# A change to a kernel

A Trainium2 kernel in raw Bass. Each change is traced through the code before it is run; then its result is given, and at the end why.

## The inputs

From the reference program:

~~~python
D_MODEL = 1024
BATCH = 1
SEQ = 1024
DEPTH = 1
N_HEADS = 8
HEAD_DIM = 64
N_KV_HEADS = 2
GROUP = N_HEADS // N_KV_HEADS
ATTN_WIDTH = N_HEADS * HEAD_DIM
KV_WIDTH = 2 * N_KV_HEADS * HEAD_DIM
N_NSA_BRANCHES = 3
CMP_BLOCK = 32
CMP_STRIDE = 16
CMP_HIDDEN = 64
SEL_BLOCK = 64
SEL_TOP_N = 16
WINDOW = 512
Q_BLOCK = 128
POOL_GROUPS = 4
POOL_GROUP_DIM = 128
POOL_WIDTH = POOL_GROUPS * POOL_GROUP_DIM
POOL_WINDOWS = (2, 4, 8, 16)
N_MIXERS = 2
D_FF = 4 * D_MODEL
IN_WIDTH = ATTN_WIDTH + N_NSA_BRANCHES * KV_WIDTH + N_NSA_BRANCHES * N_HEADS + POOL_WIDTH + N_MIXERS * D_MODEL
EPS = 1e-6
NEG = -1e30
FORCE = 1e6
kernel_name = "nsa_pool_gated_hybrid"
_drawn_inputs = setup_inputs
def setup_inputs(seed: int = 0) -> dict:
    key = jax.random.key(seed)
    ks = jax.random.split(key, 16)
    def nrm(k, shape, fan_in):
        return jax.random.normal(k, shape, jnp.float32) * (fan_in ** -0.5)
    def gain(k, shape):
        return 1.0 + 0.02 * jax.random.normal(k, shape, jnp.float32)
    return {
        "x": jax.random.normal(ks[0], (BATCH, SEQ, D_MODEL), jnp.float32),
        "norm1_g": gain(ks[1], (DEPTH, D_MODEL)),
        "w_in": nrm(ks[2], (DEPTH, D_MODEL, IN_WIDTH), D_MODEL),
        "cmp_pe": 0.02 * jax.random.normal(ks[3], (DEPTH, 2, CMP_BLOCK, HEAD_DIM), jnp.float32),
        "cmp_w1": nrm(ks[4], (DEPTH, 2, CMP_BLOCK, HEAD_DIM, CMP_HIDDEN), CMP_BLOCK * HEAD_DIM),
        "cmp_w2": nrm(ks[5], (DEPTH, 2, CMP_HIDDEN, HEAD_DIM), CMP_HIDDEN),
        "w_attn_proj": nrm(ks[6], (DEPTH, ATTN_WIDTH, D_MODEL), ATTN_WIDTH),
        "w_pool": nrm(ks[7], (DEPTH, POOL_GROUPS, POOL_GROUP_DIM, POOL_GROUP_DIM), POOL_GROUP_DIM),
        "pool_scale": gain(ks[8], (DEPTH, POOL_WIDTH)),
        "w_pool_proj": nrm(ks[9], (DEPTH, POOL_WIDTH, D_MODEL), POOL_WIDTH),
        "w_out": nrm(ks[10], (DEPTH, D_MODEL, D_MODEL), D_MODEL),
        "norm2_g": gain(ks[11], (DEPTH, D_MODEL)),
        "w_ff1": nrm(ks[12], (DEPTH, D_MODEL, D_FF), D_MODEL),
        "w_ff2": nrm(ks[13], (DEPTH, D_FF, D_MODEL), D_FF),
        "final_g": gain(ks[14], (D_MODEL,)),
    }
def setup_inputs(seed=0):
    import zlib
    import numpy as np
    out = dict(_drawn_inputs(seed))
    spreads = {}
    factors = {'norm1_g': 4.742,
     'cmp_pe': 200.0,
     'pool_scale': 18.338,
     'norm2_g': 13.312,
     'final_g': 23.653}
    for name, (base, spread) in spreads.items():
        noise = np.random.default_rng([zlib.crc32(name.encode()), seed]).standard_normal(out[name].shape)
        drawn = base * np.exp(spread * noise) if base else spread * noise
        out[name] = __import__('jax').numpy.asarray(drawn.astype(out[name].dtype))
    for name, factor in factors.items():
        out[name] = (out[name] * factor).astype(out[name].dtype)
    return out
~~~

## The kernel

This version passes the check below. Parts that the changes do not touch are left out, as marked.

~~~python
import concourse.bass as bass
from concourse import mybir
from contextlib import ExitStack
def hybrid_trunk(nc, x, norm1_g, w_in, cmp_pe, cmp_w1, cmp_w2, w_attn_proj, w_pool, pool_scale,
                 w_pool_proj, w_out, norm2_g, w_ff1, w_ff2, final_g, out):
    f32 = mybir.dt.float32
    f32r = mybir.dt.float32r
    ALU = mybir.AluOpType
    ACT = mybir.ActivationFunctionType
    P = 128
    S, D = x.shape[1], x.shape[2]
    KT = D // P
    TT = S // P
    HALF = 512
    FF = w_ff1.shape[2]
    HEADS, HD, GROUPS = 8, 64, 2
    GR = HEADS // GROUPS
# ... lines 18 to 27 left out
    U_POOL, U_GATE, U_KC, U_VC, U_KS, U_VS, U_KW, U_VW, U_Q = 0, 4, 5, 6, 7, 8, 9, 10, 11
    N1 = 15
    NZ = N1
# ... lines 31 to 33 left out
    ROUNDS = FF // D
# ... lines 35 to 47 left out
    with ctx:
        def sem(name):
            return ctx.enter_context(nc.semaphore(name))
# ... lines 51 to 58 left out
        def place(name, shape, dt=f32):
            off = cursor[0]
            cursor[0] += size_of(shape)
            assert cursor[0] <= END, (name, cursor[0] - END)
            return nc.alloc_sbuf_tensor_at(name, shape, dt, offset=off)
        wraw = place("wraw", [P, 2, KT, P])
        whi = place("whi", [P, 2, KT, P], f32r)
        wlo = place("wlo", [P, 2, KT, P], f32r)
        ahi = place("ahi", [P, KT, S], f32r)
# ... lines 68 to 75 stand in the diff
        rms = place("rms", [P, TT])
        rstd = place("rstd", [P, TT])
        gates = place("gates", [P, TT, HEADS, 3])
        cvalid = place("cvalid", [P, 1])
        mx = place("mx", [P, 2, GR, 3])
        nb = place("nb", [P, 2, GR, 3])
# ... lines 82 to 119 left out
        cursor[0] = REGION
        xt = place("xt", [P, TT, D])
        after_x = cursor[0]
        cw1 = place("cw1", [P, 2, CBLOCK // 2, HD])
        cw2 = place("cw2", [HD, 2, 2 * HD])
        pet = place("pet", [CBLOCK // 2, 2, 2 * HD])
# ... lines 126 to 134 stand in the diff
        tB = place("tB", [P, PAD + S])
        icnt = place("icnt", [P, 4, PAD])
        wp = place("wp", [P, 4, P])
        gate_t = place("gate_t", [P, TT * NG])
        assert cursor[0] <= after_x
        cursor[0] = STAGE
# ... lines 141 to 158 left out
        xr = place("xr", [P, 2, D])
# ... lines 160 to 178 left out
        gfb = place("gfb", [P, D])
        sqo = place("sqo", [P, D])
        ost = place("ost", [P, 2, D])
        psU = ctx.enter_context(nc.psum_tensor("psU", [P, 4, HALF], f32))
        psX = ctx.enter_context(nc.psum_tensor("psX", [P, 4, HALF], f32))
        psS0 = psU[:, 0:2, :].rearrange("p b n -> p (b n)")
        psS1 = psU[:, 2:4, :].rearrange("p b n -> p (b n)")
        proj = nc.dram_tensor("proj_scratch", [N1 * P, S], f32).ap()
        oscr = nc.dram_tensor("attn_scratch", [HEADS * HD, S], f32).ap()
        zscr = nc.dram_tensor("gate_scratch", [2 * D, S], f32).ap()
        x_in = [sem(f"x_in{t}") for t in range(TT)]
        const_in, gain_t, gain_ready = sem("const_in"), sem("gain_t"), sem("gain_ready")
        w_raw = [sem("w_raw0"), sem("w_raw1")]
        w_hi, w_lo = sem("w_hi"), sem("w_lo")
        u_done = sem("u_done")
        ev = [sem("ev0"), sem("ev1")]
# ... lines 195 to 201 stand in the diff
        icnt_ready, pad_ready = sem("icnt_ready"), sem("pad_ready")
        st_z = [sem("st_z0"), sem("st_z1")]
        cw_in, kc_in, vc_in = sem("cw_in"), sem("kc_in"), sem("vc_in")
        misc, misc_ev = sem("misc"), sem("misc_ev")
        k_hi, v_hi, gate_tanh = sem("k_hi"), sem("v_hi"), sem("gate_tanh")
# ... lines 207 to 220 left out
        res = [sem("res0"), sem("res1")]
        relu = [sem("relu0"), sem("relu1")]
        h2_hi, h2_lo = sem("h2_hi"), sem("h2_lo")
        sq_sum, ms_done, r2_ready, mul_r2 = sem("sq_sum"), sem("ms_done"), sem("r2_ready"), sem("mul_r2")
        rsq_ready, hid_hi, hid_lo = sem("rsq_ready"), sem("hid_hi"), sem("hid_lo")
# ... lines 226 to 231 stand in the diff
        def proj_col(n):
            return O_POOL + P * n if n < U_GATE else O_GATE if n == U_GATE else O_GATE - 6 * P + P * (n - U_KC) if n < U_Q \
                else P * (n - U_Q)
        first_block = [0]
        for g, i in ITER:
            first_block.append(first_block[-1] + len(blocks(i)))
        def chunk(it, r):
            b = blocks(ITER[it][1])
            lo, hi = [round(len(b) * c / GR) for c in (r, r + 1)]
            return [(first_block[it] + k, k, *b[k]) for k in range(lo, hi)]
# ... lines 242 to 256 left out
        def fin_bank(t):
            return (psU if t >= 6 else psX)[:, 2 * (t % 2):2 * (t % 2) + 2].rearrange("p b n -> p (b n)")
        block = ctx.enter_context(nc.Block())
        @block.sync
        def _(sp):
            def load(n, src, slot):
# ... lines 263 to 272 stand in the diff
                sp.dma_start(xt[:, t, :], x[0, t * P:(t + 1) * P, :]).then_inc(x_in[t], 16)
            sp.dma_start(wraw[:, 1], w_in_u[:, :, bass.ds(proj_col(1), P)]).then_inc(w_raw[1], 16)
            sp.dma_start(cw1[:], cmp_w1[0].rearrange("b (j l) d h -> (l d) b j h", l=2)).then_inc(cw_in, 16)
            sp.dma_start(cw2[:, :, 0:HD], cmp_w2[0].rearrange("b h e -> h b e")).then_inc(cw_in, 16)
            sp.dma_start(cw2[:, :, HD:], cmp_w2[0].rearrange("b h e -> h b e")).then_inc(cw_in, 16)
            sp.dma_start(pet[:], cmp_pe[0].rearrange("b (j l) d -> j b (l d)", l=2)).then_inc(cw_in, 16)
            def load_unit(n):
                if n < N1:
                    load(n, w_in_u[:, :, bass.ds(proj_col(n), P)], n % 2)
                elif n < N3:
                    q = n - NZ
                    load(n, w_in_u[:, :, bass.ds(O_MERGE + (q % 2) * D + (q // 2) * P, P)], n % 2)
                else:
                    load_ab(n, n % 2, n - N3)
            def load_parts(n, slot, low, high):
                sp.wait_ge(w_hi, n - 1)
                sp.wait_ge(w_lo, n - 1)
                sp.dma_start(wraw[:, slot, 0:4], low).then_inc(w_raw[slot], 16)
                sp.dma_start(wraw[:, slot, 4:8], high).then_inc(w_raw[slot], 16)
            def load_ab(n, slot, m):
                load_parts(n, slot, w_ap_u[:, :, bass.ds(P * m, P)], w_pp_u[:, :, bass.ds(P * m, P)])
            def rows(unit):
                sp.wait_ge(st_proj[unit % 2], 16 * (unit // 2 + 1))
                return proj[unit * P:(unit + 1) * P, :]
            def load_shifted(dst, unit, s):
                src = rows(unit).rearrange("(g d) t -> d g t", d=HD)
                sp.dma_start(dst[0:HD], src).then_inc(s, 16)
                sp.dma_start(dst[HD:P, :, 0:S - 1], src[:, :, 1:S]).then_inc(s, 16)
            def load_twice(dst, unit, s):
                src = rows(unit).rearrange("(g d) t -> d g t", d=HD)
                for side in range(2):
                    sp.dma_start(dst[side * HD:(side + 1) * HD], src).then_inc(s, 16)
            def load_q(it):
# ... lines 306 to 308 left out
                src = proj[U_Q * P + g * GR * HD:U_Q * P + (g + 1) * GR * HD, i * P:(i + 1) * P]
                for side in range(2):
                    sp.dma_start(qraw[side * HD:(side + 1) * HD, it % 2], src.rearrange("(r d) t -> d r t", d=HD)) \
# ... lines 312 to 314 left out
            for n in range(N1):
# ... lines 316 to 318 left out
                if n == U_GATE:
                    for unit in range(4):
                        src = rows(unit)
# ... lines 322 to 339 left out
                if n == 12:
                    sp.wait_ge(misc, N_MISC)
                    load_twice(ldA, U_KW, kw_in)
                    for unit in (U_Q, U_Q + 1):
                        src = rows(unit)
# ... lines 345 to 380 left out
            def load_x(t, peeled, slot):
                if not peeled:
                    sp.wait_ge(xr_t, t - 1)
                sp.dma_start(xr[:, slot], x[0, bass.ds(P * t, P), :]).then_inc(xr_in[slot], 16)
# ... lines 385 to 413 left out
            def load_up(r):
                with sp.Fori(0, KT // 2) as j:
                    for u in range(2):
                        load(N5 + u + 2 * j + 2 * KT * r, w_ff1_u[:, :, bass.ds(D * r + P * 2 * j + P * u, P)], (N5 + u) % 2)
# ... lines 418 to 427 left out
            for i in range(HALVES):
                m = i % KT
                load(NL + i, w_ff2_u[:, KT * (ROUNDS - 1):KT * ROUNDS, m * P:(m + 1) * P], (NL + i) % 2)
                if i == 3:
                    sp.wait_ge(u_done, 2 * NL)
                    sp.dma_start(gfb[:], final_g.partition_broadcast(P)).then_inc(gf_in, 16)
# ... lines 434 to 440 left out
        def _(pool):
# ... lines 442 to 446 left out
            link(pool.memset(ident[:], 0.0))
            link(pool.affine_select(out=ident[:], in_=ident[:], compare_op=ALU.not_equal, fill=1.0, base=0,
                                    pattern=[[-1, P]], channel_multiplier=1))
            pool.memset(ones[:], 1.0)
            link(pool.memset(qscale[:], 1.0))
            for j in range(4):
                for side in range(2):
# ... lines 454 to 465 stand in the diff
                      allow_small_or_imprecise_dtypes=True)
            link(pool.iota(TC[:], pattern=[[-P, TT], [CSTRIDE, CP]], base=CBLOCK - 1, channel_multiplier=-1,
                           allow_small_or_imprecise_dtypes=True))
            pool.affine_select(out=T1[:], in_=T1[:], compare_op=ALU.is_ge, fill=NEG, base=S - P,
                               pattern=[[-1, S]], channel_multiplier=1)
            link(pool.affine_select(out=TW[:], in_=TW[:], compare_op=ALU.is_ge, fill=NEG, base=WIN_TILES * P,
                                    pattern=[[-1, (WIN_TILES + 1) * P]], channel_multiplier=1))
            link(pool.affine_select(out=TC[:], in_=TC[:], compare_op=ALU.is_ge, fill=NEG, base=-(CBLOCK - 1),
                                    pattern=[[P, TT], [-CSTRIDE, CP]], channel_multiplier=1))
            link(pool.affine_select(out=TW[:, 0:P], in_=TW[:, 0:P], compare_op=ALU.is_gt, fill=NEG, base=0,
                                    pattern=[[1, P]], channel_multiplier=-1))
            link(pool.memset(TC[:, :, NCMP:CP], NEG))
# ... lines 478 to 483 stand in the diff
            link(pool.iota(icnt[:], pattern=[[0, 4], [1, PAD]], base=1, channel_multiplier=0,
                           allow_small_or_imprecise_dtypes=True))
            for k in range(4):
                last = pool.tensor_scalar(icnt[:, k], icnt[:, k], float(2 ** (k + 1)), None, ALU.min)
            last.then_inc(pad_ready, 1)
            pool.memset(chid[:, :, :, NCMP:CP], 0.0).then_inc(consts, 1)
            for n in range(NZ + 2, N3):
                pool.wait_ge(w_hi, n + 1)
                pool.wait_ge(w_lo, n)
                nc.gpsimd.tensor_tensor(wlo[:, n % 2], wraw[:, n % 2], whi[:, n % 2].bitcast(f32), ALU.subtract).then_inc(w_lo, 1)
            for m in range(KT):
                for h in range(2):
# ... lines 496 to 498 left out
                    if m == 0:
                        pool.tensor_tensor(sqa[:, h * HALF:(h + 1) * HALF], xs, xs, ALU.mult).then_inc(sq_sum, 1)
                    else:
                        link(pool.tensor_tensor(sqt[:], xs, xs, ALU.mult))
# ... lines 503 to 507 left out
        def _(act):
            def split_hi(n, slot, raw_count, first=False):
                act.wait_ge(w_raw[slot], raw_count)
                if not first:
                    act.wait_ge(u_done, 2 * (n - 1))
                nc.scalar.activation(whi[:, slot], wraw[:, slot], ACT.Copy).then_inc(w_hi, 1)
            def root(t):
# ... lines 515 to 522 stand in the diff
                    act.wait_ge(ss_ready, t)
                nc.scalar.activation(sqj[:], xt[:, t, :], ACT.Square, accum_out=ssum[:, t:t + 1]).then_inc(ss_ready, 1)
                if t >= 1:
# ... lines 526 to 535 stand in the diff
                if reuse is not None:
# ... lines 537 to 543 stand in the diff
                step[0] = s
                act.wait_ge(misc, s)
            def gelu_tanh_of(b):
                act.wait_ge(gelu_arg, b + 1)
                nc.scalar.activation(cz[:, 0:GROUPS * NCMP], cv[:, 0:GROUPS * NCMP], ACT.Tanh, scale=GELU_C).then_inc(gelu_tanh, 1)
            def value_hi(s, vt, q):
                act.wait_ge(misc, s)
                ps = psX[:, (s - 1) % 4].rearrange("p (t g d) -> p t g d", t=4, g=GROUPS)
                nc.scalar.activation(vt[:, 4 * q:4 * q + 4, :, 0:HD], ps, ACT.Copy).then_inc(v_hi, 1)
            def key_hi(dst, src, s):
                act.wait_ge(s, 32)
                nc.scalar.activation(dst[:], src[:], ACT.Copy).then_inc(k_hi, 1)
            def query_hi(it):
# ... lines 557 to 559 left out
                nc.scalar.activation(qh[:, it % 2], qraw[:, it % 2], ACT.Copy).then_inc(q_hi, 1)
            for n in range(N1):
# ... lines 562 to 565 left out
                evac_proj(n, n % 2, slice(n, n + 1), 16 * (n // 2) if n >= 2 else None)
# ... lines 567 to 574 left out
                if n == 12:
                    act.wait_ge(misc, 17)
                    nc.scalar.activation(gate_t[:], psX[:, 16 % 4, 0:TT * NG], ACT.Tanh, scale=0.5).then_inc(gate_tanh, 1)
# ... lines 578 to 581 left out
            def exponentials(it, r, k):
                g, i = ITER[it]
                lo, hi = branch_cols(i)[k]
                if k == 0:
                    act.wait_ge(nb_ready, it * GR + r + 1)
                nc.scalar.activation(PB[it % 2][:, r, lo:hi], PB[it % 2][:, r, lo:hi], ACT.Exp,
                                     scale=2.0 ** -(g * GR + r + 1), bias=nb[:, it % 2, r, k:k + 1],
                                     accum_out=esum[:, it % 2, r, k:k + 1]).then_inc(exp_done, 1)
            def prob_hi(B, kind):
# ... lines 591 to 594 left out
                nc.scalar.activation(pth[0:rows, B % 2], psX[0:rows, B % 2], ACT.Copy).then_inc(pt_hi, 1)
            def out_half(it):
# ... lines 597 to 599 left out
                nc.scalar.activation(otmp[:], psX[HD:P, 2], ACT.Copy).then_inc(o_half, 1)
            def gate_hi(q, h):
# ... lines 602 to 604 left out
                nc.scalar.activation(zst[:, h], psX[:, 3], ACT.Tanh, scale=0.5).then_inc(z_ready, 1)
# ... lines 606 to 629 left out
            def part_hi(dst, src):
                nc.scalar.activation(dst, src, ACT.Copy).then_inc(yo_hi, 1)
# ... lines 632 to 642 left out
            def mixed(n, slot, m, t_slot, need, tile):
                split_hi(n + 1, (slot + 1) % 2, need)
                act.wait_ge(xr_t, m + 1)
                nc.scalar.activation(xT[:, 0:4, bass.ds(P * m, P)],
                                     psX[:, 2 * t_slot].rearrange("p (k t) -> p k t", k=4), ACT.Copy).then_inc(xT_a, 1)
                for h in range(2):
                    act.wait_ge(c_sum, 2 * m + h + 1)
                    nc.scalar.activation(ahi[:, bass.ds(m, 1), h * HALF:(h + 1) * HALF], ct[:, h:h + 1], ACT.Copy,
# ... lines 651 to 655 left out
            def out_evac(m):
                for h in range(2):
                    act.wait_ge(res[h], m + 1)
                    nc.scalar.activation(h2hi[:, bass.ds(m, 1), h * HALF:(h + 1) * HALF], xT[:, bass.ds(m, 1), h * HALF:(h + 1) * HALF],
                                         ACT.Copy, scale=g2[:, bass.ds(m, 1)]).then_inc(h2_hi, 1)
# ... lines 661 to 665 left out
            def up_evac(n, u, s, t):
                for h in range(2):
                    act.wait_ge(u_done, 2 * n + h + 1)
                    nc.scalar.activation(rel[:, h], psU[:, 2 * u + h], ACT.Relu).then_inc(relu[h], 1)
                for h in range(2):
                    act.wait_ge(rsq_ready, s + h + 1)
                    nc.scalar.activation(ahi[:, bass.ds(t, 1), h * HALF:(h + 1) * HALF], rsq[:, h:h + 1], ACT.Copy).then_inc(hid_hi, 1)
# ... lines 673 to 694 left out
            for i in range(HALVES):
                if i + 1 < HALVES:
# ... lines 697 to 699 left out
                    nc.scalar.activation(whi[:, n % 2], wraw[:, n % 2], ACT.Copy).then_inc(w_hi, 1)
# ... lines 701 to 709 left out
        def _(dve):
# ... lines 711 to 715 left out
            def split_lo(n, slot):
                dve.wait_ge(w_hi, n + 1)
                nc.vector.tensor_tensor(wlo[:, slot], wraw[:, slot], whi[:, slot].bitcast(f32), ALU.subtract).then_inc(w_lo, 1)
            def mean_sq(t):
                dve.wait_ge(ss_ready, t + 1)
                nc.vector.tensor_scalar(msq[:, t:t + 1], ssum[:, t:t + 1], 1.0 / D, EPS, ALU.mult, ALU.add).then_inc(ms_ready, 1)
            def normalize(t):
# ... lines 723 to 739 stand in the diff
                if t + 1 < TT:
                    mean_sq(t + 1)
                normalize(t)
# ... lines 743 to 756 stand in the diff
                dve.wait_ge(misc, step[0])
                return psX[:, (step[0] - 1) % 4]
            def pool_mix(k):
                cur, bufs = up[:, k], [tA, tB]
                for d in range(k + 1):
# ... lines 762 to 765 left out
                nc.vector.tensor_tensor(dst[:, PAD:2 * PAD], cur[:, PAD:2 * PAD], icnt[:, k], ALU.mult)
                link(nc.vector.tensor_scalar(dst[:, 2 * PAD:], cur[:, 2 * PAD:], 2.0 ** -(k + 1), None, ALU.mult))
                nc.vector.tensor_tensor(up[:, k, PAD:], dst[:, PAD:], up[:, k, PAD:], ALU.subtract).then_inc(pooled, 1)
                dve.wait_ge(pooled, k + 1)
            def take_y(s):
                k, h = s // 2, s % 2
                ps = wait_misc()
                nc.vector.tensor_scalar(yraw[:, k, h * HALF:(h + 1) * HALF], ps, psc[:, k:k + 1], None,
                                        ALU.mult).then_inc(misc_ev, 1)
            def value_lo(vt, q, count):
                ps = wait_misc().rearrange("p (t g d) -> p t g d", t=4, g=GROUPS)
                dve.wait_ge(v_hi, count)
                nc.vector.tensor_tensor(vt[:, 4 * q:4 * q + 4, :, HD:], ps, vt[:, 4 * q:4 * q + 4, :, 0:HD].bitcast(f32),
                                        ALU.subtract).then_inc(misc_ev, 1)
            def key_lo(b, dst, src):
                dve.wait_ge(k_hi, b + 1)
                nc.vector.tensor_tensor(dst[HD:P], src[HD:P], dst[HD:P].bitcast(f32), ALU.subtract).then_inc(k_ready, 1)
            n2 = GROUPS * NCMP
            def hidden(b):
                ps = wait_misc()
                link(nc.vector.tensor_scalar(cu[:, b, 0:n2], ps[0:HD, 0:n2], cb[:, b:b + 1], None, ALU.add))
                link(nc.vector.tensor_tensor(cv[:, 0:n2], cu[:, b, 0:n2], cu[:, b, 0:n2], ALU.mult))
                link(nc.vector.tensor_scalar(cv[:, 0:n2], cv[:, 0:n2], 0.044715, 1.0, ALU.mult, ALU.add))
                nc.vector.tensor_tensor(cv[:, 0:n2], cv[:, 0:n2], cu[:, b, 0:n2], ALU.mult).then_inc(gelu_arg, 1)
                dve.wait_ge(gelu_tanh, b + 1)
                nc.vector.scalar_tensor_tensor(out=chid[:, b, :, 0:NCMP], in0=cz[:, 0:n2].rearrange("p (g c) -> p g c", g=GROUPS),
                                               scalar=1.0, in1=cu[:, b, 0:n2].rearrange("p (g c) -> p g c", g=GROUPS),
                                               op0=ALU.add, op1=ALU.mult).then_inc(misc_ev, 1)
            def compressed(b):
                ps = wait_misc()[:, 0:P]
                if b == 0:
                    link(nc.vector.tensor_scalar(kcs[:], ps, 0.5, None, ALU.mult))
                    link(nc.vector.tensor_copy(kC[:].rearrange("p g c -> p (g c)"), kcs[:]))
                    nc.vector.tensor_tensor(kC[HD:P].rearrange("p g c -> p (g c)"), kcs[HD:P],
                                            kC[HD:P].rearrange("p g c -> p (g c)").bitcast(f32), ALU.subtract).then_inc(misc_ev, 1)
                else:
                    link(nc.vector.tensor_scalar(kcs[0:CP], ps[0:CP], 0.5, None, ALU.mult))
                    kv = kcs[0:CP].rearrange("c (g d) -> c g d", g=GROUPS)
                    link(nc.vector.tensor_copy(vC[:, :, 0:HD], kv))
                    nc.vector.tensor_tensor(vC[:, :, HD:], kv, vC[:, :, 0:HD].bitcast(f32), ALU.subtract).then_inc(misc_ev, 1)
            def query_lo(it):
                dve.wait_ge(q_hi, it + 1)
                nc.vector.tensor_tensor(ql[:, it % 2], qraw[:, it % 2], qh[:, it % 2].bitcast(f32), ALU.subtract).then_inc(q_lo, 1)
            for n in range(N1):
# ... lines 810 to 813 left out
                evac_proj(n, n % 2, slice(n, n + 1), 16 * (n // 2) if n >= 2 else None)
# ... lines 815 to 830 left out
                if n == 8:
                    dve.wait_ge(consts, 2)
# ... lines 833 to 846 left out
                if n == 12:
                    wait_misc()
                    dve.wait_ge(gate_tanh, 1)
                    link(nc.vector.tensor_scalar(gates[:].rearrange("p t h b -> p (t h b)"), gate_t[:], 1.0, 0.5, ALU.add, ALU.mult))
                    nc.vector.tensor_scalar(gates[:, 0, :, 0:1], gates[:, 0, :, 0:1], cvalid[:, 0:1], None, ALU.mult).then_inc(misc_ev, 1)
# ... lines 852 to 855 left out
            def maxima(it, r):
# ... lines 857 to 861 left out
                if it == 1 and r == 0:
                    for slot in range(2):
                        dve.wait_ge(st_proj[slot], 16 * ((N1 + 1 - slot) // 2))
# ... lines 865 to 875 left out
                nc.vector.tensor_scalar(nb[:, it % 2, r], mx[:, it % 2, r], -2.0 ** -(head + 1), None, ALU.mult).then_inc(nb_ready, 1)
            def weights(it, r):
# ... lines 878 to 883 left out
                nc.vector.tensor_tensor(w[:, 0:2], gates[:, i, head, 1:3], w[:, 0:2], ALU.mult)
                link(nc.vector.tensor_tensor(w[:, 2:3], gates[:, i, head, 0:1], w[:, 2:3], ALU.mult))
                for k, (lo, hi) in enumerate(branch_cols(i)):
                    last = nc.vector.tensor_scalar(row[:, r, lo:hi], row[:, r, lo:hi], w[:, k:k + 1], None, ALU.mult)
                last.then_inc(p_ready, 1)
            def prob_lo(B, kind):
                rows = CP if kind == "cmp" else P
                dve.wait_ge(pt_hi, B + 1)
                nc.vector.tensor_tensor(ptl[0:rows, B % 2], psX[0:rows, B % 2], pth[0:rows, B % 2].bitcast(f32),
                                        ALU.subtract).then_inc(pt_lo, 1)
            def out_sum(it):
# ... lines 895 to 897 left out
                nc.vector.tensor_tensor(ostg[:, it % 2], psX[0:HD, 2], otmp[:], ALU.add).then_inc(o_ready, 1)
# ... lines 899 to 922 left out
            def part_lo(dst, src, hi, count):
                dve.wait_ge(yo_hi, count)
                nc.vector.tensor_tensor(dst, src, hi.bitcast(f32), ALU.subtract).then_inc(yo_lo, 1)
            dve.wait_ge(w_lo, N3)
            split_lo(N3, N3 % 2)
            for h in range(2):
                cols = slice(h * HALF, (h + 1) * HALF)
                part_lo(ylo[:, :, cols], yraw[:, :, cols], yhi[:, :, cols], h + 1)
            part_lo(olo[:, 0:2], oraw[0][:], ohi[:, 0:2], 3)
            for h in range(2):
                cols = slice(h * HALF, (h + 1) * HALF)
# ... lines 934 to 936 left out
            def mix(n, slot, m, t_slot, need):
                split_lo(n + 1, (slot + 1) % 2)
                dve.wait_ge(xr_t, m + 1)
                nc.vector.tensor_copy(xT[:, 4:8, bass.ds(P * m, P)],
                                      psX[:, 2 * t_slot + 1].rearrange("p (k t) -> p k t", k=4)).then_inc(xT_v, 1)
                for h in range(2):
                    dve.wait_ge(u_done, 2 * n + h + 1)
                    dve.wait_ge(mg_in[h], 16 * (m + 1))
                    nc.vector.scalar_tensor_tensor(out=mt[:, 0], in0=mg[:, h, 0], scalar=1.0, in1=psU[:, 2 * h], op0=ALU.add,
                                                   op1=ALU.mult)
                    nc.vector.scalar_tensor_tensor(out=mt[:, 1], in0=mg[:, h, 1], scalar=1.0, in1=psU[:, 2 * h + 1], op0=ALU.add,
                                                   op1=ALU.mult).then_inc(ab_read, 1)
# ... lines 949 to 951 left out
                for h in range(2):
                    cols = slice(h * HALF, (h + 1) * HALF)
                    dve.wait_ge(c_hi, 2 * m + h + 1)
                    nc.vector.scalar_tensor_tensor(out=alo[:, bass.ds(m, 1), cols], in0=ct[:, h:h + 1], scalar=0.5,
                                                   in1=ahi[:, bass.ds(m, 1), cols].bitcast(f32), op0=ALU.mult,
                                                   op1=ALU.subtract).then_inc(c_lo, 1)
# ... lines 958 to 964 left out
            def out_evac(n, u, m, s):
                for h in range(2):
                    dve.wait_ge(u_done, 2 * n + h + 1)
                    cols = slice(h * HALF, (h + 1) * HALF)
                    nc.vector.tensor_tensor(xT[:, bass.ds(m, 1), cols], psU[:, 2 * u + h:2 * u + h + 1],
                                            xT[:, bass.ds(m, 1), cols], ALU.add).then_inc(res[h], 1)
                for h in range(2):
                    cols = slice(h * HALF, (h + 1) * HALF)
                    dve.wait_ge(h2_hi, s + h + 1)
                    nc.vector.scalar_tensor_tensor(out=h2lo[:, bass.ds(m, 1), cols], in0=xT[:, bass.ds(m, 1), cols],
                                                   scalar=g2[:, bass.ds(m, 1)], in1=h2hi[:, bass.ds(m, 1), cols].bitcast(f32),
                                                   op0=ALU.mult, op1=ALU.subtract).then_inc(h2_lo, 1)
# ... lines 977 to 981 left out
            def up_evac(s, c, t):
                for h in range(2):
                    dve.wait_ge(relu[h], c + 1)
                    nc.vector.tensor_tensor(rsq[:, h], rel[:, h], rel[:, h], ALU.mult).then_inc(rsq_ready, 1)
                for h in range(2):
                    dve.wait_ge(hid_hi, s + h + 1)
                    nc.vector.tensor_tensor(alo[:, bass.ds(t, 1), h * HALF:(h + 1) * HALF], rsq[:, h:h + 1],
                                            ahi[:, bass.ds(t, 1), h * HALF:(h + 1) * HALF].bitcast(f32), ALU.subtract).then_inc(hid_lo, 1)
                dve.wait_ge(hid_lo, s + 2)
            def down_evac(n, u, m, s):
                for h in range(2):
                    cols = slice(h * HALF, (h + 1) * HALF)
                    dve.wait_ge(u_done, 2 * n + h + 1)
                    nc.vector.tensor_tensor(f2t[:, h], psU[:, 2 * u + h], r2[:, cols], ALU.mult).then_inc(mul_r2, 1)
                    dve.wait_ge(mul_r2, s + h + 1)
                    nc.vector.tensor_tensor(xT[:, bass.ds(m, 1), cols], xT[:, bass.ds(m, 1), cols], f2t[:, h:h + 1], ALU.add).then_inc(res[h], 1)
            def norm2_factor():
                for h in range(2):
                    cols = slice(h * HALF, (h + 1) * HALF)
                    dve.wait_ge(ms_done, h + 1)
                    link(nc.vector.tensor_scalar(r2[:, cols], psX[:, h], 1.0 / D, EPS, ALU.mult, ALU.add))
# ... lines 1003 to 1023 left out
            def mean_f(t):
                dve.wait_ge(fin_ss, t + 1)
                nc.vector.tensor_scalar(msq[:, t:t + 1], ssum[:, t:t + 1], 1.0 / D, EPS, ALU.mult, ALU.add).then_inc(fin_ms, 1)
            def result(t):
                dve.wait_ge(fin_rms, t + 1)
                nc.vector.reciprocal(rstd[:, t:t + 1], rms[:, t:t + 1]).then_inc(fin_r, 1)
# ... lines 1030 to 1032 left out
                nc.vector.scalar_tensor_tensor(out=ost[:, t % 2], in0=fin_bank(t), scalar=rstd[:, t:t + 1], in1=gfb[:],
                                               op0=ALU.mult, op1=ALU.mult).then_inc(fin_o, 1)
            for i in range(HALVES):
                m, h = i % KT, i // KT
                cols = slice(h * HALF, (h + 1) * HALF)
# ... lines 1038 to 1040 left out
                nc.vector.tensor_tensor(f2t[:, i % 2], psU[:, i % 4], r2[:, cols], ALU.mult).then_inc(mul_r2, 1)
# ... lines 1042 to 1053 left out
        @block.tensor
        def _(pe):
            def three(ps, slot, k, w, hi, lo, cols, start, stop):
                nc.tensor.matmul(ps, whi[:, slot, w], hi[:, k, cols], start=start, stop=False)
                nc.tensor.matmul(ps, whi[:, slot, w], lo[:, k, cols], start=False, stop=False)
                return nc.tensor.matmul(ps, wlo[:, slot, w], hi[:, k, cols], start=False, stop=stop)
# ... lines 1060 to 1081 stand in the diff
                        pe.wait_ge(h_lo, 4 * (h + 1))
                        if peeled >= 2:
                            pe.wait_ge(ev[h], n - 1)
                return before
            step = [0]
            J = CBLOCK // 2
            def bank():
# ... lines 1089 to 1091 left out
                return psX[:, (step[0] - 1) % 4]
            def encodings():
                pe.wait_ge(cw_in, 64)
                b = bank()
                for br in range(2):
                    last = nc.tensor.transpose(b[:, br * J:(br + 1) * J], pet[:, br], ident[0:J, 0:J])
                last.then_inc(misc, 1)
            def encodings_hidden():
                pe.wait_ge(misc_ev, 1)
                b = bank()
# ... lines 1102 to 1105 left out
            def hidden(br, src, s):
                pe.wait_ge(s, 32)
                b = bank()
                for j in range(J):
                    rhs = src[:, :, 2 * j:2 * j + CSTRIDE * (NCMP - 1) + 1:CSTRIDE]
                    last = nc.tensor.matmul(b[0:HD, 0:GROUPS * NCMP], cw1[:, br, j], rhs, start=(j == 0), stop=(j == J - 1))
                last.then_inc(misc, 1)
            def compressed(br):
                pe.wait_ge(misc_ev, step[0])
                b = bank()
# ... lines 1116 to 1121 left out
            def pool_product(k, h):
                if h == 0:
                    pe.wait_ge(pooled, k + 1)
                nc.tensor.matmul(bank(), wp[:, k], up[:, k, PAD + h * HALF:PAD + (h + 1) * HALF], start=True, stop=True).then_inc(misc, 1)
            def value_turn(src, s, q):
                if q == 0:
                    pe.wait_ge(s, 16)
                b = bank()
                for t in range(4):
                    last = nc.tensor.transpose(b[:, t * P:(t + 1) * P], src[:, (4 * q + t) * P:(4 * q + t + 1) * P], ident[:])
                last.then_inc(misc, 1)
            def gate_turn():
                pe.wait_ge(gate_in, 16)
                b = bank()
                for t in range(TT):
# ... lines 1137 to 1143 stand in the diff
                    encodings_hidden()
                if n == 8:
                    hidden(0, ldA, kc_in)
                if n == 9:
                    compressed(0)
                    hidden(1, ldB, vc_in)
# ... lines 1150 to 1189 left out
            def turn(it, B, kind, kb):
# ... lines 1191 to 1195 left out
                for r in range(GR):
                    last = nc.tensor.transpose(psX[0:width, B % 2, r * P:(r + 1) * P], PB[it % 2][:, r, col:col + width], ident[:])
                last.then_inc(t_done, 1)
            def values(it, B, kind, kb):
# ... lines 1200 to 1206 left out
                nc.tensor.matmul(psX[:, 2], v, pth[0:rows, B % 2], start=first, stop=False)
                nc.tensor.matmul(psX[:, 2], v, ptl[0:rows, B % 2], start=False, stop=final).then_inc(pv_done, 1)
            def gates(q, lo, hi):
                n, slot = NZ + q, (NZ + q) % 2
                for h, k in [divmod(c, KT) for c in range(lo, hi)]:
                    if h == 0 and k == 0:
                        pe.wait_ge(w_lo, n + 1)
                    if k == 0 and (q or h):
                        pe.wait_ge(z_ready, 2 * q + h)
                    last = three(psX[:, 3], slot, k, k, ahi, alo, slice(h * HALF, (h + 1) * HALF), k == 0, k == KT - 1)
# ... lines 1217 to 1223 left out
            for r, (lo, hi) in enumerate(((2, 6), (6, 10), (10, 13), (13, 2 * KT))):
                scores(0, r)
                gates(0, lo, hi)
            pending = []
            for it in range(NIT):
                for r in range(GR):
# ... lines 1230 to 1232 left out
                    q, g0, g1 = gate_share(it, r)
                    lead = g1 - g0 if it == r == 0 or not todo else 0
                    share = [g0 + lead + (g1 - g0 - lead) * k // max(1, 2 * len(todo)) for k in range(2 * len(todo) + 1)]
# ... lines 1236 to 1250 left out
            def mixers(n, slot, m, t_slot, peeled):
# ... lines 1252 to 1259 left out
                for k in range(KT):
                    last = nc.tensor.transpose(psX[:, 2 * t_slot + k // 4, (k % 4) * P:(k % 4 + 1) * P], xr[:, t_slot, k * P:(k + 1) * P], ident[:])
                last.then_inc(xr_t, 1)
                pe.wait_ge(w_lo, n + 1)
                def pool_part(h):
                    for k in range(4):
                        three(psU[:, 2 * h + 1], slot, k, 4 + k, yhi, ylo, slice(h * HALF, (h + 1) * HALF), k == 0, k == 3)
                def attention_part(h):
                    for k in range(4):
                        if peeled == 0 and k % 2 == 0:
                            pe.wait_ge(yo_lo, 3 if k == 0 else 4 + h)
                        last = three(psU[:, 2 * h], slot, k, k, ohi, olo, slice(h * HALF, (h + 1) * HALF), k == 0, k == 3)
# ... lines 1272 to 1288 left out
            def out_before(m, first):
                def before(h, k):
                    if k == 0 and first:
                        pe.wait_ge(ab_read, 2 * KT - 1 + m)
                    if first:
                        pe.wait_ge(c_lo, 2 * k + h + 1)
                    if k == 0 and not first:
                        pe.wait_ge(res[h], m - 1)
                return before
            for u in range(2):
                unit(N4 + u, (N4 + u) % 2, ahi, alo, 2 * u, out_before(u, True))
            with pe.Fori(1, KT // 2) as j:
                for u in range(2):
                    unit(N4 + u + 2 * j, (N4 + u) % 2, ahi, alo, 2 * u, out_before(2 * j + u, False))
            def up_before(r, t, first):
                def before(h, k):
                    if k == 0 and first:
                        pe.wait_ge(res[h], KT * r + (KT - 1) + t)
                    elif k == 0:
                        pe.wait_ge(relu[h], KT * r + t - 1)
                    if first:
                        pe.wait_ge(h2_lo, 2 * k + h + 1)
                return before
            def down_before(r, m, first):
                def before(h, k):
                    if k == 0 and first:
                        pe.wait_ge(relu[h], KT * r + (KT - 1) + m)
                    elif k == 0:
                        pe.wait_ge(res[h], KT * r + (KT - 1) + m)
                    if first:
                        pe.wait_ge(hid_lo, 2 * KT * r + 2 * k + h + 1)
                return before
            def norm2_sums():
                pe.wait_ge(sq_sum, 2 * KT)
                for h in range(2):
                    nc.tensor.matmul(psX[:, h], ones[:], sqa[:, h * HALF:(h + 1) * HALF], start=True, stop=True).then_inc(ms_done, 1)
            def mlp_round(r, first_round=False, ways=2):
                for which, before, hi, lo in ((0, up_before, h2hi, h2lo), (1, down_before, ahi, alo))[:ways]:
                    n = N5 + KT * which
                    for u in range(2):
                        unit(n + u + 2 * KT * r, (n + u) % 2, hi, lo, 2 * u, before(r, u, True))
                    if first_round and which == 0:
                        norm2_sums()
                    with pe.Fori(1, KT // 2) as j:
                        for u in range(2):
                            unit(n + u + 2 * j + 2 * KT * r, (n + u) % 2, hi, lo, 2 * u, before(r, 2 * j + u, False))
# ... lines 1335 to 1338 left out
            def last_turn(t):
# ... lines 1340 to 1342 left out
                for k in range(KT):
                    last = nc.tensor.transpose(fin_bank(t)[:, k * P:(k + 1) * P], xT[:, k, t * P:(t + 1) * P], ident[:])
                last.then_inc(fin_t, 1)
            for i in range(HALVES):
                h = i // KT
                pe.wait_ge(w_lo, NL + i + 1)
# ... lines 1349 to 1352 left out
                for k in range(KT):
                    if i % KT == 0:
                        pe.wait_ge(hid_lo, 2 * KT * (ROUNDS - 1) + 2 * k + h + 1)
                    last = three(psU[:, i % 4], (NL + i) % 2, k, k, ahi, alo, slice(h * HALF, (h + 1) * HALF), k == 0, k == KT - 1)
# ... lines 1357 to 1361 left out
_INS = ['x', 'norm1_g', 'w_in', 'cmp_pe', 'cmp_w1', 'cmp_w2', 'w_attn_proj', 'w_pool', 'pool_scale',
        'w_pool_proj', 'w_out', 'norm2_g', 'w_ff1', 'w_ff2', 'final_g']
# ... lines 1364 to 1382 left out
~~~

## The check

Each version is built for the chip and then run in the instruction-level simulator with its race detector on. The run must end, and the outputs must be finite and agree with the reference within bounds. A version can fail by a data race, a semaphore race, a deadlock, NaN or inf, wrong values, a read of memory that it has not written, or a refusal by the build. The simulator fills memory that was never written with NaN and refuses most reads of bytes that still belong to an earlier tile.

## Change 1, to the kernel above

~~~diff
--- before.py
+++ after.py
@@ -68,8 +68,8 @@
         alo = place("alo", [P, KT, S], f32r)
         ident = place("ident", [P, P])
         ones = place("ones", [P, P])
-        gcol = place("gcol", [P, 2 * KT + 4])
-        g1, g2, psc = gcol[:, 0:KT], gcol[:, KT:2 * KT], gcol[:, 2 * KT:]
+        gcol = place("gcol", [P, KT + 4])
+        g2, psc = gcol[:, 0:KT], gcol[:, KT:]
         qscale = place("qscale", [P, N1])
         ssum = place("ssum", [P, TT])
         msq = place("msq", [P, TT])
@@ -126,9 +126,9 @@
         chid = place("chid", [HD, 2, GROUPS, CP])
         assert after_x == QUERIES and cursor[0] <= STAGE
         cursor[0] = STAGE
-        hraw = place("hraw", [P, 2, KT, P])
+        g1b = place("g1b", [P, D])
         sqj = place("sqj", [P, D])
-        grow = place("grow", [2 * KT + 4, P])
+        grow = place("grow", [KT + 4, P])
         cursor[0] = REGION
         up = place("up", [P, 4, PAD + S])
         tA = place("tA", [P, PAD + S])
@@ -195,7 +195,8 @@
         consts = sem("consts")
         chain_p, chain_v = sem("chain_p"), sem("chain_v")
         ss_ready, ms_ready, rms_ready, rstd_ready = sem("ss_ready"), sem("ms_ready"), sem("rms_ready"), sem("rstd_ready")
-        xs_ready, xt_ready, hraw_ready, h_hi, h_lo = sem("xs_ready"), sem("xt_ready"), sem("hraw_ready"), sem("h_hi"), sem("h_lo")
+        g1_in, xg_ready = sem("g1_in"), sem("xg_ready")
+        xs_ready, xt_ready, h_hi, h_lo = sem("xs_ready"), sem("xt_ready"), sem("h_hi"), sem("h_lo")
         st_proj = [sem("st_proj0"), sem("st_proj1")]
         u_in, pool_w_in, pooled = sem("u_in"), sem("pool_w_in"), sem("pooled")
         gate_in, vs_in, vw_in, ks_in, kw_in = sem("gate_in"), sem("vs_in"), sem("vw_in"), sem("ks_in"), sem("kw_in")
@@ -226,6 +227,7 @@
         gf_in, fin_t, fin_ss, fin_ms, fin_rms, fin_r, fin_o = (sem("gf_in"), sem("fin_t"), sem("fin_ss"),
                                                              sem("fin_ms"), sem("fin_rms"), sem("fin_r"), sem("fin_o"))
         st_out = [sem("st_out0"), sem("st_out1")]
+        BY_POOL = (1, 2, 4, 5, 7)
         def raw_need(n):
             twice = [c for c in range(N3, N4 + 1) if c <= n and c % 2 == n % 2]
             return 16 * (n // 2 + 1) + 16 * len(twice)
@@ -263,10 +265,12 @@
                 sp.wait_ge(w_hi, n - 1)
                 sp.wait_ge(w_lo, n - 1)
                 sp.dma_start(wraw[:, slot], src).then_inc(w_raw[slot], 16)
-            for lo, src in ((0, norm1_g), (KT, norm2_g), (2 * KT, pool_scale)):
+            for lo, src in ((0, norm2_g), (KT, pool_scale)):
                 rows = src[0].rearrange("(k p) -> k p", p=P)
                 sp.dma_start(grow[lo:lo + rows.shape[0]], rows).then_inc(const_in, 16)
-            for t in range(4):
+            sp.dma_start(xt[:, 0, :], x[0, 0:P, :]).then_inc(x_in[0], 16)
+            sp.dma_start(g1b[:], norm1_g.partition_broadcast(P)).then_inc(g1_in, 16)
+            for t in range(1, 4):
                 sp.dma_start(xt[:, t, :], x[0, t * P:(t + 1) * P, :]).then_inc(x_in[t], 16)
             sp.dma_start(wraw[:, 0], w_in_u[:, :, bass.ds(proj_col(0), P)]).then_inc(w_raw[0], 16)
             for t in range(4, TT):
@@ -454,12 +458,11 @@
                     last = pool.memset(qscale[side * HD:(side + 1) * HD, U_Q + j:U_Q + j + 1],
                                        2.0 ** (2 * j + side + 1) * HD ** -0.5)
             last.then_inc(consts, 1)
-            def h_low(t):
-                pool.wait_ge(h_hi, t + 1)
-                nc.gpsimd.tensor_tensor(alo[:, :, t * P:(t + 1) * P], hraw[:, t % 2],
-                                        ahi[:, :, t * P:(t + 1) * P].bitcast(f32), ALU.subtract).then_inc(h_lo, 1)
-            for t in range(TT):
-                h_low(t)
+            pool.wait_ge(consts, 1)
+            pool.wait_ge(g1_in, 16)
+            for t in BY_POOL:
+                pool.wait_ge(ss_ready, t + 1)
+                nc.gpsimd.tensor_tensor(xt[:, t, :], xt[:, t, :], g1b[:], ALU.mult).then_inc(xg_ready, 1)
             pool.iota(T1[:], pattern=[[1, S]], base=-(S - P), channel_multiplier=-1,
                       allow_small_or_imprecise_dtypes=True)
             pool.iota(TW[:], pattern=[[1, (WIN_TILES + 1) * P]], base=-WIN_TILES * P, channel_multiplier=-1,
@@ -478,6 +481,7 @@
             link(pool.memset(cvalid[:], 1.0))
             link(pool.affine_select(out=cvalid[:], in_=cvalid[:], compare_op=ALU.is_ge, fill=0.0, base=-(CBLOCK - 1),
                                     pattern=[[0, 1]], channel_multiplier=1))
+            pool.wait_ge(xt_ready, TT)
             pool.memset(up[:, :, 0:PAD], 0.0)
             pool.memset(tA[:, 0:PAD], 0.0)
             pool.memset(tB[:, 0:PAD], 0.0)
@@ -515,8 +519,10 @@
                 act.wait_ge(ms_ready, t + 1)
                 nc.scalar.activation(rms[:, t:t + 1], msq[:, t:t + 1], ACT.Sqrt).then_inc(rms_ready, 1)
             def h_high(t):
-                act.wait_ge(hraw_ready, t + 1)
-                nc.scalar.activation(ahi[:, :, t * P:(t + 1) * P], hraw[:, t % 2], ACT.Copy).then_inc(h_hi, 1)
+                act.wait_ge(xt_ready, t + 1)
+                for q in range(2):
+                    nc.scalar.activation(ahi[:, 4 * q:4 * q + 4, t * P:(t + 1) * P],
+                                         psX[:, 2 * (t % 2) + q].rearrange("p (k t) -> p k t", k=4), ACT.Copy).then_inc(h_hi, 1)
             for t in range(TT):
                 act.wait_ge(x_in[t], 16)
                 if t:
@@ -526,10 +532,10 @@
                     root(t - 1)
                 if t == 2:
                     split_hi(0, 0, 16, first=True)
-                if t >= 3:
-                    h_high(t - 3)
+                if t >= 2:
+                    h_high(t - 2)
             root(TT - 1)
-            for t in range(TT - 3, TT):
+            for t in range(TT - 2, TT):
                 h_high(t)
             def evac_proj(n, slot, col, reuse=None):
                 act.wait_ge(u_done, 2 * n + 1)
@@ -537,7 +543,7 @@
                     act.wait_ge(st_proj[slot], reuse)
                 nc.scalar.activation(stage[:, slot, 0:HALF], psU[:, 2 * slot], ACT.Copy, scale=qscale[:, col]).then_inc(ev[0], 1)
             act.wait_ge(consts, 1)
-            act.wait_ge(h_lo, TT)
+            act.wait_ge(xs_ready, TT)
             step = [0]
             def wait_misc(s):
                 assert s == step[0] + 1, (s, step)
@@ -723,17 +729,22 @@
                 dve.wait_ge(rms_ready, t + 1)
                 nc.vector.reciprocal(rstd[:, t:t + 1], rms[:, t:t + 1]).then_inc(rstd_ready, 1)
                 dve.wait_ge(rstd_ready, t + 1)
-                nc.vector.tensor_scalar(xt[:, t, :], xt[:, t, :], rstd[:, t:t + 1], None, ALU.mult).then_inc(xs_ready, 1)
-            def gain(t):
-                dve.wait_ge(xt_ready, t + 1)
-                if t >= 2:
-                    dve.wait_ge(h_lo, t - 1)
+                if t in BY_POOL:
+                    dve.wait_ge(xg_ready, BY_POOL.index(t) + 1)
+                    nc.vector.tensor_scalar(xt[:, t, :], xt[:, t, :], rstd[:, t:t + 1], None, ALU.mult).then_inc(xs_ready, 1)
+                else:
+                    dve.wait_ge(g1_in, 16)
+                    nc.vector.scalar_tensor_tensor(out=xt[:, t, :], in0=xt[:, t, :], scalar=rstd[:, t:t + 1], in1=g1b[:],
+                                                   op0=ALU.mult, op1=ALU.mult).then_inc(xs_ready, 1)
+            def h_low(t):
                 for q in range(2):
-                    last = nc.vector.tensor_tensor(hraw[:, t % 2, 4 * q:4 * q + 4], psX[:, 2 * (t % 2) + q].rearrange("p (k t) -> p k t", k=4),
-                                                   g1[:, 4 * q:4 * q + 4].unsqueeze(2).broadcast_to([P, 4, P]), ALU.mult)
-                last.then_inc(hraw_ready, 1)
+                    dve.wait_ge(h_hi, 2 * t + q + 1)
+                    last = nc.vector.tensor_tensor(alo[:, 4 * q:4 * q + 4, t * P:(t + 1) * P],
+                                                   psX[:, 2 * (t % 2) + q].rearrange("p (k t) -> p k t", k=4),
+                                                   ahi[:, 4 * q:4 * q + 4, t * P:(t + 1) * P].bitcast(f32), ALU.subtract)
+                last.then_inc(h_lo, 1)
             dve.wait_ge(gain_t, 1)
-            nc.vector.tensor_copy(gcol[:], psU[:, 0, 0:2 * KT + 4]).then_inc(gain_ready, 1)
+            nc.vector.tensor_copy(gcol[:], psU[:, 0, 0:KT + 4]).then_inc(gain_ready, 1)
             dve.wait_ge(gain_ready, 1)
             mean_sq(0)
             for t in range(TT):
@@ -743,14 +754,13 @@
                 if t == 2:
                     split_lo(0, 0)
                 if t >= 1:
-                    gain(t - 1)
-            gain(TT - 1)
+                    h_low(t - 1)
+            h_low(TT - 1)
             def evac_proj(n, slot, col, reuse=None):
                 dve.wait_ge(u_done, 2 * n + 2)
                 if reuse is not None:
                     dve.wait_ge(st_proj[slot], reuse)
                 nc.vector.tensor_scalar(stage[:, slot, HALF:], psU[:, 2 * slot + 1], qscale[:, col], None, ALU.mult).then_inc(ev[1], 1)
-            dve.wait_ge(h_lo, TT)
             step = [0]
             def wait_misc():
                 step[0] += 1
@@ -1060,22 +1070,30 @@
             def unit(n, slot, hi, lo, bank, before=None):
                 pe.wait_ge(w_lo, n + 1)
                 for h in range(2):
-                    for k in range(KT):
-                        if before:
-                            before(h, k)
-                        last = three(psU[:, bank + h], slot, k, k, hi, lo, slice(h * HALF, (h + 1) * HALF), k == 0, k == KT - 1)
+                    part(h, 0, KT, slot, hi, lo, bank, before)
+            def part(h, k0, k1, slot, hi, lo, bank, before=None):
+                for k in range(k0, k1):
+                    if before:
+                        before(h, k)
+                    last = three(psU[:, bank + h], slot, k, k, hi, lo, slice(h * HALF, (h + 1) * HALF), k == 0, k == KT - 1)
+                if k1 == KT:
                     last.then_inc(u_done, 1)
             pe.wait_ge(consts, 1)
-            pe.wait_ge(const_in, 48)
-            nc.tensor.transpose(psU[:, 0, 0:2 * KT + 4], grow[:], ident[0:2 * KT + 4, 0:2 * KT + 4]).then_inc(gain_t, 1)
+            pe.wait_ge(const_in, 32)
+            nc.tensor.transpose(psU[:, 0, 0:KT + 4], grow[:], ident[0:KT + 4, 0:KT + 4]).then_inc(gain_t, 1)
             pe.wait_ge(gain_ready, 1)
             for t in range(TT):
                 pe.wait_ge(xs_ready, t + 1)
                 if t >= 2:
-                    pe.wait_ge(hraw_ready, t - 1)
+                    pe.wait_ge(h_lo, t - 1)
                 for k in range(KT):
                     last = nc.tensor.transpose(psX[:, 2 * (t % 2) + k // 4, (k % 4) * P:(k % 4 + 1) * P], xt[:, t, k * P:(k + 1) * P], ident[:])
                 last.then_inc(xt_ready, 1)
+                if t in (TT - 3, TT - 2):
+                    pe.wait_ge(w_lo, 1)
+                    pe.wait_ge(h_lo, TT // 2)
+                    k0 = KT // 2 * (t - (TT - 3))
+                    part(0, k0, k0 + KT // 2, 0, ahi, alo, 0)
             def proj_before(n, peeled):
                 def before(h, k):
                     if k == 0:
@@ -1137,7 +1155,10 @@
                     last = nc.tensor.transpose(b[:, t * NG:(t + 1) * NG], gtd[:, t * P:(t + 1) * P], ident[0:NG, 0:NG])
                 last.then_inc(misc, 1)
             for n in range(N1):
-                unit(n, n % 2, ahi, alo, 2 * (n % 2), proj_before(n, n))
+                if n == 0:
+                    part(1, 0, KT, 0, ahi, alo, 0, proj_before(n, n))
+                else:
+                    unit(n, n % 2, ahi, alo, 2 * (n % 2), proj_before(n, n))
                 if n == 6:
                     encodings()
                 if n == 7:
~~~

### Trace

1. Hunks in order.
- `gcol` becomes `[P, KT + 4]` = 12 columns and `g1` goes.
- At STAGE, `hraw` (8 KiB) is replaced by `g1b` (4 KiB); `grow` has 12 rows.
- Semaphores `g1_in` and `xg_ready` are new; `hraw_ready` goes. `BY_POOL = (1, 2, 4, 5, 7)`.
- SP: two constant loads, then x tile 0, then `g1b`, then x tiles 1 to 3.
- Pool: `h_low` goes. Pool multiplies five x tiles in place by `g1b`, and waits for `xt_ready` 8 before clearing `up`, `tA`, `tB`.
- ACT: `h_high` reads psX directly in two instructions, one step earlier; its later wait becomes `xs_ready, TT`.
- DVE: `normalize` applies rstd (and the gain on tiles 0, 3, 6); `h_low` computes `alo` from psX; `h_lo, TT` is no longer waited on.
- PE: `part` is split from `unit`; half 0 of unit 0 runs after transposes 5 and 6; the n = 0 trip does only half 1.

2. Constants. `norm2_g` gives 8 rows at 0 and `pool_scale` gives 512/128 = 4 rows at 8, so 12 rows and two DMAs. PE waits `const_in, 32`, the full count. The transpose uses `ident[0:12, 0:12]` and writes 12 psU columns, and DVE copies 12. `g2` is columns 0 to 7 and `psc` is 8 to 11. Every byte is written before it is read.

3. `sp.dma_start(g1b[:], norm1_g.partition_broadcast(P))`: are the shapes right? `norm1_g` is (1, 1024), as `src[0]` for its neighbours shows, whereas the existing use, `final_g`, is (1024,). The source may therefore be [128, 1, 1024] against `g1b` [128, 1024]. Element counts and row order agree: each partition gets 1024 contiguous floats. A source may repeat in a DMA. Whether the builder demands equal ranks is not printed, and the Trainium skill does not say. If it accepts the shapes, the values are right. This remains a build risk.

4. Pool in-place product. Pool waits `g1_in` 16, then for t = 1 `ss_ready` 2, which ACT raises when Square of tile 1 completes, itself after `x_in[1]`. So neither the load nor the Square read overlaps Pool's write. DVE for t = 1 waits `xg_ready` 1, t = 2 waits 2, t = 4 waits 3, t = 5 waits 4, t = 7 waits 5. Pool is the only incrementer and Pool's tiles come in that order. For tiles 0, 3, 6 DVE waits `g1_in` 16 and reads `rstd` after `rstd_ready`. The mean square is taken from the raw tile in both branches, so x·g·rstd is the right value. Operands are all SBUF fp32 starting at partition 0, legal for Pool and DVE.

5. PSUM slots. Transpose t writes psX banks 2(t%2) and 2(t%2)+1. ACT raises `h_hi` to 2t+1 and 2t+2. DVE waits `2 * t + q + 1` before touching bank q, so ACT has left that bank; ACT's q = 1 read is in the other bank. Does PE at t = 2 overwrite too early? It waits `h_lo` 1, raised by the last instruction of `h_low(0)`, behind both ACT reads; the first DVE instruction is ahead of it in DVE's strict FIFO. At t = 7 it waits 6, i.e. `h_low(5)`. No bank collision. Each DVE subtraction has one PSUM input, and the outputs are SBUF.

6. Could the new interleaving deadlock?
- First trips: ACT t = 2 does Square 2, `root(1)`, `split_hi(0)`, `h_high(0)`. That needs `xt_ready` 1, from `xs_ready` 1. DVE t = 1 does `mean_sq(2)` (Square 2, earlier in ACT's trip), `normalize(1)`, `h_low(0)`: `h_hi` 2 arrives.
- DVE t = 2: `mean_sq(3)` needs Square 3 at ACT t = 3, whose predecessors are complete. `normalize(2)` needs `root(2)`, supplied by `mean_sq(2)`. `split_lo` needs `w_hi` 1, then `h_low(1)` needs `h_high(1)` from ACT t = 3.
- Middle: ACT t = 5 does `h_high(3)` after transpose 3, which needs `xs_ready` 4 and `h_lo` 2. DVE t = 4 needs Square 5 and then runs `h_low(3)`, giving `h_lo` 4.
- PE after t = 5 waits `w_lo` 1 and `h_lo` 4; neither depends on a later PE instruction. Then t = 6 needs `xs_ready` 7 and `h_lo` 5, from ACT t = 6 and DVE t = 5, which need only transpose 4.
- Last: ACT `h_high(6)` and `h_high(7)` follow the loop, and DVE ends with `h_low(7)`.
The order closes without a cycle.

7. Early matmuls. At t = 5, k0 = 0, k = 0..3; at t = 6, k0 = 4, k = 4..7, with `u_done` raised to 1 once. Columns 0:512 are tiles 0 to 3, covered by `h_lo` 4, and `ahi` behind it. psU bank 0 was read by the `gcol` copy, closed by `gain_ready`. Transpose 6 between the two parts lands in psX banks 0 and 1, so its bit clearing cannot touch psU's open group. Then `part(1, 0, KT, ...)` uses bank 1, and its `before` waits `pe.wait_ge(h_lo, 4 * (h + 1))` = 8. `u_done` becomes 2, as the evacuation waits expect. The skipped `w_lo` wait was already met at t = 5.

8. Removed waits and STAGE reuse. If `stage` lies over `g1b` and `sqj` (its placement is left out), who still reads them when unit 0 is evacuated? ACT waits `xs_ready` 8, after DVE's last use; tile 7 also implies `xg_ready` 5, thus all Pool reads. DVE's evacuation waits `u_done` 2, behind `xs_ready` 8 through PE. `grow` was read before `gain_t`. ACT's last `sqj` write precedes `ss_ready` 8. These orders hold on both halves.

9. REGION reuse. `up`, `tA`, `tB` and `icnt` overlay `xt`; Pool's clears follow `pool.wait_ge(xt_ready, TT)`, after all transposes, behind which stand the ACT, Pool and DVE accesses. `T1`, `TW` and `TC` are now written before that wait; their placement is left out. The SP load of `wp` has its wait in left-out lines. `chid` clears come even later in order, and `consts` reaches 2 as before. Pool's own wait on `consts` 1 is met by the qscale memset.

10. PSUM later: misc work in psX starts after PE's `h_lo` 8 wait, so no `h_low` read remains. Splitting hi and lo straight from fp32 PSUM keeps hi + lo equal to the gained value; only rounding order differs.

11. Weighing. No ordering, count or value fault is found. The riskiest new access is the in-place scaling of `xt` by Pool, closed by `pool.wait_ge(ss_ready, t + 1)` and DVE's `xg_ready` wait. What remains is the rank of the broadcast source of step 3, which would be a build refusal, and the unseen placements. A pass is forecast.

Verdict before the run: it passes the check (chance of passing: 77 in 100).

### Result

The version passed the check.

## Why change 1 passed

A near version failed with a data race:

~~~text
RaceCondition: Serialization hazard (Pool instruction with Q7 core 0 writing SBUF partitions 64-79 then Pool instruction with Q7 core 4 writing SBUF partitions 64-79): the earlier instruction is Pool instruction #17 and engine Pool is only synchronized with Pool instructions through #9 when the current instruction issues; two Q7 cores both reading, or both writing, the same 16 SBUF partitions at the same time can corrupt data and hang the Pool engine (seen on trn2 hardware). Make the Pool engine wait for the earlier instruction's completion before it issues the current one.
Earlier instruction:
[cut]
~~~

From that version to this one:

~~~diff
--- before.py
+++ after.py
@@ -459,4 +459,5 @@
                                        2.0 ** (2 * j + side + 1) * HD ** -0.5)
             last.then_inc(consts, 1)
+            pool.wait_ge(consts, 1)
             pool.wait_ge(g1_in, 16)
             for t in BY_POOL:
~~~

The weak point is Pool's neighbourhood, not its data. The last `qscale` memset, with side 1, starts at partition `HD` = 64, so Q7 core 0 writes partitions 64-79. The next compute instruction, `nc.gpsimd.tensor_tensor(xt[:, t, :], xt[:, t, :], g1b[:], ALU.mult)`, starts at partition 0, so core 4 writes 64-79. The tensors differ, yet both cores write through the same 16 partitions.

The rule comes from the message: Pool must wait for the earlier instruction's completion before it issues the current one. The Trainium skill's GPSIMD page adds that consecutive Pool instructions are no barrier between cores. `pool.wait_ge(consts, 1)` supplies the wait, since `last.then_inc(consts, 1)` sits on that memset. The near version differs by that line alone and fails with core 0 then core 4 on 64-79; the message says Pool is synchronized through #9, and the eight `qscale` memsets of the loop follow the linked one, which makes the last of them #17.

The other waits do not replace it. `g1_in` comes from a DMA, and `ss_ready` 2 from ACT's Square of tile 1, issued before `root(0)`; neither follows `consts`. The old kernel was protected indirectly: Pool's `h_hi` wait led back through `hraw_ready` and `xt_ready` to PE, which had waited `consts` 1.

On a chip. No chip run of this version is shown, and a pass in the simulator leaves that open.

The trace in hindsight. The outcome was right, but the trace never closed the risk that the near version shows. Step 1 omits the added `pool.wait_ge(consts, 1)`, step 4 checks data order, counts and operand legality but not which Q7 cores write the partitions, and step 9 says merely that the wait "is met by the qscale memset", not what it orders. Steps 4 to 7 decided the forecast.

Step 6 is false where `xs_ready` 7 and `h_lo` 5 come "from ACT t = 6 and DVE t = 5": `xs_ready` 7 is `normalize(6)` in DVE t = 6, and it needs Square 7 (through `mean_sq(7)`) and `root(6)`, both in ACT t = 7. There is still no cycle.

The pass settles step 3's broadcast shape for the build. Steps 8 and 9 rested on left-out placements and waits.

To carry over. When a change puts a Pool instruction starting at partition 0 behind one starting at partition 64, check that Pool itself waits for the earlier one's completion, even if their tensors differ, and whether a removed wait used to give that order indirectly.
